# Crossed block order for the first up-projection stream of layer 0, with k-by-k interleaving of its opening pieces on the tensor engine

A Trainium2 kernel in raw Bass, reviewed for correctness before it was run.

## The reference

~~~python
import math
import jax, jax.numpy as jnp
from jax import lax
import numpy as np
D_MODEL = 2048
BATCH = 1
SEQ = 256
DEPTH = 2
N_MIXERS = 2
N_ATTN_LAYERS = (DEPTH + 1) // 2
N_SSM_LAYERS = DEPTH // 2
N_HEADS = 16
HEAD_DIM = D_MODEL // N_HEADS
DILATED_GROUPS = ((128, 1), (512, 4), (2048, 16))
N_DGROUPS = len(DILATED_GROUPS)
ATTN_BLOCK = 128
QK_COLS = N_DGROUPS * N_HEADS * HEAD_DIM
V_COLS = N_HEADS * HEAD_DIM
ATTN_IN_COLS = 2 * QK_COLS + V_COLS
SSM_GROUP = 16
SSM_NGROUPS = D_MODEL // SSM_GROUP
SSM_STATE = 64
STEP_MIN = 0.001
STEP_MAX = 0.1
D_FF = 5632
CONV_W = 3
EPS = 1e-6
kernel_name = "hybrid_dilated_attn_s5_convffn_adaln"
def rms_norm(x, g):
    xf = x.astype(jnp.float32)
    y = xf * lax.rsqrt(jnp.mean(xf * xf, axis=-1, keepdims=True) + EPS)
    return (y * g.astype(jnp.float32)).astype(x.dtype)
def alibi_slopes():
    return 2.0 ** (-8.0 * jnp.arange(1, N_HEADS + 1, dtype=jnp.float32) / N_HEADS)
def dilated_branch(q, k, v, window, dilation):
    B, T, H, dh = q.shape
    blk = ATTN_BLOCK
    span = window // dilation
    L = -(-T // dilation)
    nb = -(-L // blk)
    Lp = nb * blk
    Tp = Lp * dilation
    def to_classes(a):
        a = jnp.pad(a, ((0, 0), (0, Tp - T), (0, 0), (0, 0)))
        a = a.reshape(B, Lp, dilation, H, dh).transpose(0, 2, 1, 3, 4)
        return a.reshape(B, dilation, nb, blk, H, dh)
    def with_prev(a):
        prev = jnp.pad(a, ((0, 0), (0, 0), (1, 0), (0, 0), (0, 0), (0, 0)))[:, :, :-1]
        return jnp.concatenate([prev, a], axis=3)
    qb = to_classes(q)
    kk = with_prev(to_classes(k))
    vv = with_prev(to_classes(v))
    s = jnp.einsum('brnqhc,brnkhc->brnhqk', qb, kk,
                   preferred_element_type=jnp.float32) * (HEAD_DIM ** -0.5)
    qi = jnp.arange(blk)[:, None]
    kj = jnp.arange(2 * blk)[None, :]
    dist = blk + qi - kj
    nidx = jnp.arange(nb)[:, None, None]
    valid = (dist >= 0) & (dist <= span) & (nidx * blk + kj - blk >= 0)
    bias = -alibi_slopes()[:, None, None] * (dist * dilation).astype(jnp.float32)
    s = jnp.where(valid[:, None], s + bias, -jnp.inf)
    m = jnp.max(s, axis=-1, keepdims=True)
    e = jnp.exp(s - m)
    den = jnp.sum(e, axis=-1, keepdims=True)
    lse = (m + jnp.log(den))[..., 0]
    p = e / den
    o = jnp.einsum('brnhqk,brnkhc->brnqhc', p, vv.astype(jnp.float32))
    o = o.reshape(B, dilation, Lp, H, dh).transpose(0, 2, 1, 3, 4).reshape(B, Tp, H, dh)[:, :T]
    lse = lse.transpose(0, 1, 2, 4, 3).reshape(B, dilation, Lp, H).transpose(0, 2, 1, 3)
    lse = lse.reshape(B, Tp, H)[:, :T]
    return o, lse
def dilated_attention(h, w_in, w_out):
    B, T, _ = h.shape
    proj = h @ w_in
    q, k, v = jnp.split(proj, [QK_COLS, 2 * QK_COLS], axis=-1)
    q = q.reshape(B, T, N_DGROUPS, N_HEADS, HEAD_DIM)
    k = k.reshape(B, T, N_DGROUPS, N_HEADS, HEAD_DIM)
    v = v.reshape(B, T, N_HEADS, HEAD_DIM)
    outs, lses = [], []
    for g, (window, dilation) in enumerate(DILATED_GROUPS):
        o, l = dilated_branch(q[:, :, g], k[:, :, g], v, window, dilation)
        outs.append(o)
        lses.append(l)
    wts = jax.nn.softmax(jnp.stack(lses, axis=0), axis=0)
    o = sum(wts[g][..., None] * outs[g] for g in range(N_DGROUPS))
    return o.reshape(B, T, V_COLS).astype(h.dtype) @ w_out
def _ssm_combine(left, right):
    a1r, a1i, b1r, b1i = left
    a2r, a2i, b2r, b2i = right
    return (a2r * a1r - a2i * a1i,
            a2r * a1i + a2i * a1r,
            a2r * b1r - a2i * b1i + b2r,
            a2r * b1i + a2i * b1r + b2i)
def _s5_core(ug, lb_re, lb_im, bb_re, bb_im, c_re, c_im):
    T = ug.shape[0]
    bu_re = jnp.einsum('tgc,gpc->tgp', ug, bb_re)
    bu_im = jnp.einsum('tgc,gpc->tgp', ug, bb_im)
    ar = jnp.broadcast_to(lb_re, (T,) + lb_re.shape)
    ai = jnp.broadcast_to(lb_im, (T,) + lb_im.shape)
    _, _, xr, xi = lax.associative_scan(_ssm_combine, (ar, ai, bu_re, bu_im), axis=0)
    return jnp.einsum('tgp,gcp->tgc', xr, c_re) - jnp.einsum('tgp,gcp->tgc', xi, c_im)
def s5_mixer(h, w_in, log_step, a_re, a_im, b_re, b_im, c_re, c_im, d_skip, w_gate, w_out):
    B, T, _ = h.shape
    f32 = jnp.float32
    u = (h @ w_in).astype(f32)
    ug = u.reshape(B, T, SSM_NGROUPS, SSM_GROUP)
    step = jnp.exp(log_step.astype(f32))[:, None]
    lr, li = a_re.astype(f32), a_im.astype(f32)
    mag = jnp.exp(lr * step)
    ang = li * step
    lb_re = mag * jnp.cos(ang)
    lb_im = mag * jnp.sin(ang)
    nr, ni = lb_re - 1.0, lb_im
    den = lr * lr + li * li
    coef_re = ((nr * lr + ni * li) / den)[..., None]
    coef_im = ((ni * lr - nr * li) / den)[..., None]
    br, bi = b_re.astype(f32), b_im.astype(f32)
    bb_re = coef_re * br - coef_im * bi
    bb_im = coef_re * bi + coef_im * br
    cr, ci = c_re.astype(f32), c_im.astype(f32)
    y = lax.map(lambda us: _s5_core(us, lb_re, lb_im, bb_re, bb_im, cr, ci), ug)
    y = y.reshape(B, T, D_MODEL) + d_skip.astype(f32) * u
    g = jax.nn.gelu(y).astype(h.dtype)
    g = g * jax.nn.sigmoid(g @ w_gate)
    return g @ w_out
def conv_ffn(h, w_up, conv_w, conv_b, w_down):
    T = h.shape[1]
    a = h @ w_up
    ap = jnp.pad(a, ((0, 0), (CONV_W - 1, 0), (0, 0)))
    a = conv_b + sum(conv_w[j] * ap[:, j:j + T] for j in range(CONV_W))
    gate, up = jnp.split(a, 2, axis=-1)
    return (jax.nn.silu(gate) * up) @ w_down
def setup_inputs(seed: int = 0) -> dict:
    key = jax.random.key(seed)
    ks = iter(jax.random.split(key, 32))
    f32 = jnp.float32
    def nrm(shape, std):
        return std * jax.random.normal(next(ks), shape, f32)
    D, F, G, P, C = D_MODEL, D_FF, SSM_NGROUPS, SSM_STATE, SSM_GROUP
    NA, NB = N_ATTN_LAYERS, N_SSM_LAYERS
    x = nrm((BATCH, SEQ, D), 1.0)
    c = nrm((BATCH, D), 1.0)
    ada_w = nrm((DEPTH, D, 6 * D), 0.3 * D ** -0.5)
    ada_b = nrm((DEPTH, 6 * D), 0.01)
    norm1_g = 1.0 + nrm((DEPTH, D), 0.05)
    norm2_g = 1.0 + nrm((DEPTH, D), 0.05)
    attn_w_in = nrm((NA, D, ATTN_IN_COLS), D ** -0.5)
    attn_w_out = nrm((NA, V_COLS, D), V_COLS ** -0.5)
    ssm_w_in = nrm((NB, D, D), D ** -0.5)
    ssm_log_step = jax.random.uniform(next(ks), (NB, G), f32,
                                      minval=math.log(STEP_MIN), maxval=math.log(STEP_MAX))
    ssm_a_re = -0.5 * jnp.exp(nrm((NB, G, P), 0.05))
    ssm_a_im = jnp.pi * jnp.arange(P, dtype=f32) + nrm((NB, G, P), 0.01)
    ssm_b_re = nrm((NB, G, P, C), (2.0 * C) ** -0.5)
    ssm_b_im = nrm((NB, G, P, C), (2.0 * C) ** -0.5)
    ssm_c_re = nrm((NB, G, C, P), P ** -0.5)
    ssm_c_im = nrm((NB, G, C, P), P ** -0.5)
    ssm_d = nrm((NB, D), 0.5)
    ssm_w_gate = nrm((NB, D, D), D ** -0.5)
    ssm_w_out = nrm((NB, D, D), D ** -0.5)
    ffn_w_up = nrm((DEPTH, D, 2 * F), D ** -0.5)
    ffn_conv_w = nrm((DEPTH, CONV_W, 2 * F), CONV_W ** -0.5)
    ffn_conv_b = nrm((DEPTH, 2 * F), 0.01)
    ffn_w_down = nrm((DEPTH, F, D), F ** -0.5)
    final_norm_g = 1.0 + nrm((D,), 0.05)
    return {"x": x, "c": c, "ada_w": ada_w, "ada_b": ada_b,
            "norm1_g": norm1_g, "norm2_g": norm2_g,
            "attn_w_in": attn_w_in, "attn_w_out": attn_w_out,
            "ssm_w_in": ssm_w_in, "ssm_log_step": ssm_log_step,
            "ssm_a_re": ssm_a_re, "ssm_a_im": ssm_a_im,
            "ssm_b_re": ssm_b_re, "ssm_b_im": ssm_b_im,
            "ssm_c_re": ssm_c_re, "ssm_c_im": ssm_c_im,
            "ssm_d": ssm_d, "ssm_w_gate": ssm_w_gate, "ssm_w_out": ssm_w_out,
            "ffn_w_up": ffn_w_up, "ffn_conv_w": ffn_conv_w, "ffn_conv_b": ffn_conv_b,
            "ffn_w_down": ffn_w_down, "final_norm_g": final_norm_g}
def reference(x, c, ada_w, ada_b, norm1_g, norm2_g, attn_w_in, attn_w_out,
              ssm_w_in, ssm_log_step, ssm_a_re, ssm_a_im, ssm_b_re, ssm_b_im,
              ssm_c_re, ssm_c_im, ssm_d, ssm_w_gate, ssm_w_out,
              ffn_w_up, ffn_conv_w, ffn_conv_b, ffn_w_down, final_norm_g):
    cs = jax.nn.silu(c)
    for i in range(DEPTH):
        j = i // N_MIXERS
        mod = (cs @ ada_w[i] + ada_b[i])[:, None, :]
        sh1, sc1, g1, sh2, sc2, g2 = jnp.split(mod, 6, axis=-1)
        h = rms_norm(x, norm1_g[i]) * (1.0 + sc1) + sh1
        if i % N_MIXERS == 0:
            mix = dilated_attention(h, attn_w_in[j], attn_w_out[j])
        else:
            mix = s5_mixer(h, ssm_w_in[j], ssm_log_step[j], ssm_a_re[j], ssm_a_im[j],
                           ssm_b_re[j], ssm_b_im[j], ssm_c_re[j], ssm_c_im[j],
                           ssm_d[j], ssm_w_gate[j], ssm_w_out[j])
        x = x + g1 * mix
        h = rms_norm(x, norm2_g[i]) * (1.0 + sc2) + sh2
        x = x + g2 * conv_ffn(h, ffn_w_up[i], ffn_conv_w[i], ffn_conv_b[i], ffn_w_down[i])
    return rms_norm(x, final_norm_g)
_drawn_inputs = setup_inputs
def setup_inputs(seed=0):
    import zlib
    import numpy as np
    out = dict(_drawn_inputs(seed))
    spreads = {}
    factors = {'ada_b': 5.044,
     'norm1_g': 8.0,
     'norm2_g': 4.524,
     'ssm_log_step': 64.0,
     'ssm_a_re': 64.0,
     'ssm_a_im': 64.0,
     'ssm_b_re': 64.0,
     'ssm_b_im': 64.0,
     'ssm_c_re': 64.0,
     'ssm_c_im': 64.0,
     'ssm_w_gate': 8.0,
     'ffn_conv_b': 8.0}
    for name, (base, spread) in spreads.items():
        noise = np.random.default_rng([zlib.crc32(name.encode()), seed]).standard_normal(out[name].shape)
        drawn = base * np.exp(spread * noise) if base else spread * noise
        out[name] = __import__('jax').numpy.asarray(drawn.astype(out[name].dtype))
    for name, factor in factors.items():
        out[name] = (out[name] * factor).astype(out[name].dtype)
    return out
~~~

## The kernel before

This version passed the check below.

Parts that the change does not touch are left out, as marked.

~~~python
import functools
import math
from contextlib import ExitStack
import numpy as np
import concourse.bass as bass
from concourse import mybir
F32 = mybir.dt.float32
F32R = mybir.dt.float32r
I32 = mybir.dt.int32
ALU = mybir.AluOpType
ACT = mybir.ActivationFunctionType
AX = mybir.AxisListType
P = 128
D = 2048
T = 256
KT = D // P
HEADS = 16
GROUPS = ((128, 1), (512, 4), (2048, 16))
NG = len(GROUPS)
SCALE = P ** -0.5
F = 5632
FB = F // P
HALF = FB // 2
EPS = 1e-6
SG, SC, SP_ = 128, 16, 64
TILES = SG * SP_ // P
NEG = -1e30
PIECE = 8
HI_FIRST, LO_FIRST = 4, 4
LAG = 4
RAW = 8
S5_RAW = 4
MODW = 1024
FIRST_PARTS = (0, 2, 1, 3)
EARLY, EARLY_STEPS = 9, 21
HELD = ("qkv0", "qkv1")
MODB = MODW // P
ADA = 4
WIDE = {"qkv", "ssm_out", "up1a", "up1a_end", "down1a", "up1b", "up1b_end",
        "down1b"}
CHUNK = 4
NCH = T // CHUNK
class Stream:
    def __init__(self, name, base, blocks_before, slots, uses, count, pieces, ring, tight, ada, sum_due, take_due,
                 crossed):
        self.base, self.block0, self.count, self.pieces = base, blocks_before, count, pieces
# ... lines 47 to 67 left out
def plan():
    streams, uses, base, blocks = {}, [0] * RAW, 0, 0
    last_ring = RAW
    two = [(0, PIECE, False), (PIECE, PIECE, True)]
    down = [(0, 8, False), (8, 7, False), (15, 7, True)]
    def add(name, count, nblocks, parts, ring=RAW, ada=None, sum_due=None, take_due=None,
            crossed=0):
        nonlocal base, blocks, last_ring
        pieces = [(b, *p) for p in parts for b in range(crossed)]
        pieces += [(b, *p) for b in range(crossed, nblocks) for p in parts]
        s = Stream(name, base, blocks, None, uses, count, pieces, ring, min(ring, last_ring), ada, sum_due, take_due,
                   crossed)
        streams[name] = s
        base += count * s.length
        blocks += count * s.blocks
        for j in range(ring):
            uses[j] += count * (s.length // ring)
        last_ring = ring
        return s
    spread = lambda n, steps, s0=0: {s0 + s: [(0, k) for k in range(n) if k * steps // n == s] for s in range(steps)}
    add("qkv0", 1, 28, [(0, PIECE, True)], ring=7)
    add("qkv1", 1, 28, [(PIECE, PIECE, True)], ring=7, sum_due=28 + 10, take_due=28 + 13,
        ada=(4, {10 + 2 * k: [(0, k)] for k in range(8)}))
    add("qkv", 6, 14, two, ring=7, ada=(5, spread(16, 24), {j: [(-1, 8 + j)] if j < 8 else [(0, j - 8)]
                                                           for j in range(24)}))
    add("attn_out", 1, 16, two)
    add("up0a", 3, 12, two, ada=(11, spread(16, 20, 4), spread(16, 17, 7)), sum_due=24, take_due=27)
    add("up0a_end", 1, 8, two, ada=(14, {4 + k: [(0, k)] for k in range(12)}), sum_due=22, take_due=25)
    add("down0a", 1, 16, down, ada=(15, {j: [(-1, 12 + j)] for j in range(4)}))
    add("up0b", 3, 12, two, ada=(15, spread(16, 21), spread(16, 15, 6)))
    add("up0b_end", 1, 8, two, ada=(18, spread(16, 16)), sum_due=20, take_due=23)
    add("down0b", 1, 16, down, ada=(19, spread(16, 34, 6)), sum_due=42, take_due=45)
    add("ssm_in", 1, 16, two, ring=S5_RAW)
    add("gate", 1, 16, two, ring=S5_RAW, ada=(20, spread(16, 21, 8)), crossed=4)
    add("ssm_out", 1, 16, two, ada=(21, spread(16, 28)))
    add("up1a", 1, 20, two, ada=(22, spread(16, 36)))
    add("up1a_end", 1, 24, two, ada=(23, spread(16, 36, 4)), sum_due=44, take_due=47)
    add("down1a", 2, 8, down)
    add("up1b", 5, 8, two)
    add("up1b_end", 1, 4, two)
    add("down1b", 2, 8, down)
    return streams
def run_steps(eng, count, length, step, late, done=0, carry=None, keep=False):
    def body(i, first):
        for j in range(length):
            if not first or j >= done:
                step(i, j)
            if first:
# ... lines 116 to 120 left out
            for f in late.get(j, ()):
                f(i)
    carry = carry or {}
    assert all(due < length for due in carry)
    body(0, True)
# ... lines 126 to 148 left out
def build(nc, a, out):
    st = plan()
    ctx = ExitStack()
    with ctx:
        def sb(name, shape, dt=F32):
            return ctx.enter_context(nc.sbuf_tensor(name, [P, *shape], dt))
        def bank(name, shape):
            return ctx.enter_context(nc.psum_tensor(name, [P, *shape], F32))
        def sem(name):
            return ctx.enter_context(nc.semaphore(name))
        with nc.sbuf_tensor("before", [P, 2 * HALF * T + 2 * KT * T], F32) as before:
# ... lines 160 to 273 left out
        proj = [bank("proj0", [512]), bank("proj1", [512])]
        def home(s, b):
            if b < s.crossed:
                return proj[b // 2][:, b % 2 * T:b % 2 * T + T]
# ... lines 278 to 291 left out
        ef_d = nc.dram_tensor("ef_d", [KT, P, 256], F32, kind="Internal").ap()
        cw_d = nc.dram_tensor("cw_d", [KT, P, 4 * 2 * SC], F32, kind="Internal").ap()
        lam_d = nc.dram_tensor("lam_d", [2, KT, CHUNK * 512], F32, kind="Internal").ap()
        lamr_d = nc.dram_tensor("lamr_d", [KT, 2, SC, CHUNK * 512], F32, kind="Internal").ap()
        tab_d = nc.dram_tensor("tab_d", [KT, P, 512], F32, kind="Internal").ap()
        cp_d = nc.dram_tensor("cp_d", [KT, P, 640], F32, kind="Internal").ap()
        bp_d = nc.dram_tensor("bp_d", [KT, P, 512], F32, kind="Internal").ap()
        u_d = nc.dram_tensor("u_d", [KT, P * T], F32, kind="Internal").ap()
# ... lines 300 to 349 left out
        UPS = {"up0a": 0, "up0a_end": 18, "up0b": 22, "up0b_end": 40,
# ... lines 351 to 381 left out
        def _(sp):
# ... lines 383 to 389 left out
            def first_weights(j):
                s = st["qkv0"]
                sp.wait_ge(ada_summed, 21 + j)
                blk, k0, nk, _ = s.pieces[j]
                sp.dma_start(raw[:, j % s.ring, 0:nk * P], a["w_in"][blk // 7, blk % 7][:, k0 * P:(k0 + nk) * P]).then_inc(
                    raw_in[j % s.ring], 16)
            for n in range(2 * KT):
# ... lines 397 to 403 left out
            for j in range(2):
                for e in early_at(j):
                    early_piece(e)
            def weights(name, src, done=0):
                s = st[name]
                def load(i, j):
# ... lines 410 to 414 left out
                    ahead = s.tight if isinstance(i, int) and i == 0 and j < s.ring else s.ring
                    wait(sp, lo_ready, n - ahead + 1)
                    sp.dma_start(raw[:, j % s.ring, 0:nk * P], src(i, blk)[:, k0 * P:(k0 + nk) * P]).then_inc(
                        raw_in[j % s.ring], 16)
                    if s.ada:
                        part0 = s.ada[0]
                        for late_by, k in s.parts_at(i, j):
# ... lines 422 to 426 left out
                            wait(sp, ada_used, KT * (part - 4) + k - ADA + 1)
                            sp.dma_start(ada[:, k % ADA, :], a["ada_w"][i + part0 + late_by, k]).then_inc(
                                ada_in[k % ADA], 16)
                    if name == "qkv0":
# ... lines 431 to 458 left out
        def _(act):
# ... lines 460 to 463 left out
            for dst, src in ((ident, a["ident"]), (mean_w, a["mean_w"]), (mod_b, a["ada_b"]),
                             (gains, a["gains"]), (slopes, a["slopes"]), (own, a["own"]),
                             (not_first, a["not_first"]), (dskip, a["ssm_d"]), (lane, a["lane"])):
                act.dma_start(dst[:], src).then_inc(consts_in, 16)
            act.dma_start(c_raw, a["ssm_c"]).then_inc(consts_in, 16)
            act.wait_ge(x_in, 16)
# ... lines 470 to 488 left out
            def take_root(number):
                nc.scalar.activation(primer[:], ones[:, 0:1], ACT.Sqrt)
                act.wait_ge(norm_link, 5 * number + 1)
                nc.scalar.activation(root, meansq, ACT.Sqrt).then_inc(root_ready, 1)
            def norm(number, layer, shift, k0=0, nk=KT, root_taken=False, following=None):
                if number and not root_taken:
                    take_root(number)
# ... lines 496 to 501 left out
            def block_ready(s, i, b):
                act.wait_ge(piece_done, s.number(i, s.end_of[b]) + 1)
            act.wait_ge(lam_turned, 1)
            nc.scalar.activation(lam_t, lam_ps, ACT.Copy).then_inc(lam_copied, 1)
# ... lines 506 to 511 left out
            def load_rel(i):
                act.wait_ge(block_out, 28 + 3)
                act.dma_start(rel, a["rel"]).then_inc(rel_in, 16)
            def store_lam(i):
# ... lines 516 to 534 left out
            def evacuate(s, i0, hl, m):
                def f(i):
# ... lines 537 to 544 left out
                    if s.wide:
                        nc.scalar.activation(dst, proj[(7 * hl + m) % 2][:, T:2 * T], ACT.Copy).then_inc(q_tail, 1)
                        return
                    nc.scalar.activation(dst, proj[(7 * hl + m) % 2][:, 0:T], ACT.Copy).then_inc(block_out, 1)
                return f
            def hold(b):
                def f(i):
                    block_ready(st["qkv0"], i, b)
                    nc.scalar.activation(partial[b], proj[b % 2][:, 0:T], ACT.Copy).then_inc(block_out, 1)
                return f
            def exponentials(i0, hl):
# ... lines 556 to 567 left out
            def copy_p(i0, hl):
                def f(i):
                    head = 2 * (i + i0) + hl
                    act.wait_ge(p_turned, head + 1)
                    if not i0 and not hl:
                        act.wait_ge(block_out, 28 + 14)
                    wait(act, pv_done, head)
                    nc.scalar.activation(p_t, pturn[:, 0:3 * P],
# ... lines 576 to 609 left out
            over = heads("qkv", 2, {}, carry, True)
            def plain(name, carry=None, keep=False):
                s = st[name]
                late = {}
                if name == "attn_out":
                    def first_taps(i):
                        act.wait_ge(scores_done, HEADS)
                        act.wait_ge(block_out, st["attn_out"].block0)
                        load_taps(0)
                    def factors(n):
# ... lines 620 to 670 left out
            def up(name, layer, carry):
                s = st[name]
                pair0 = UPS[name]
                f0 = pair0 - 44 * layer
                def tail(pl, side):
                    def f(i):
                        pair = pair0 + i * (s.blocks // 2) + pl
                        block_ready(s, i, 2 * pl + side)
                        wait(act, conv2, 2 * (pair - first_wide_pair) + side - 1)
                        nc.scalar.activation(whole[:, side, :], proj[side][:, T:2 * T], ACT.Copy).then_inc(up_tail, 1)
                    return f
                def tap2(pl, side):
                    def f(i):
                        pair = pair0 + i * (s.blocks // 2) + pl
                        fb = f0 + i * (s.blocks // 2) + pl
                        if s.wide:
                            act.wait_ge(block_out, s.block(i, 2 * pl + side) + 1)
                        else:
                            block_ready(s, i, 2 * pl + side)
                        wait(act, gated_ready, pair - 1)
                        nc.scalar.activation(conv[:, pl % 2, side, :], whole[:, side, :] if s.wide else proj[side][:, 0:T],
                                             ACT.Identity,
                                             bias=tap_b[:, fb, side:side + 1],
                                             scale=taps[:, fb, side, 2:3]).then_inc(conv0, 1)
                        if side == 1:
                            if s.wide:
                                act.wait_ge(conv2, 2 * (pair - first_wide_pair) + 1)
                            else:
                                act.wait_ge(block_out, s.block(i, 2 * pl) + 1)
                            nc.scalar.activation(silu[:, pl % 2, :], conv[:, pl % 2, 0, :], ACT.Silu).then_inc(silu_ready, 1)
                    return f
                def act_high(pl):
                    def f(i):
                        pair = pair0 + i * (s.blocks // 2) + pl
                        dst = pair0 % HALF + i * (s.blocks // 2) + pl
                        act.wait_ge(gated_ready, pair + 1)
                        nc.scalar.activation(a_hi[:, dst, :], gated[:, pl % 2, :], ACT.Copy).then_inc(act_hi, 1)
                    return f
                late = {}
                for pl in range(s.blocks // 2):
                    for side in range(2) if s.wide else ():
                        late.setdefault(4 * pl + 4 + 2 * side, []).append(tail(pl, side))
                    late.setdefault(4 * pl + 4 + s.wide, []).append(tap2(pl, 0))
                    late.setdefault(4 * pl + 6 + s.wide, []).append(tap2(pl, 1))
                    late.setdefault(4 * pl + 9, []).append(act_high(pl))
                return run_steps(act, s.count, s.length, high(s), late,
                                 done=(HI_FIRST + 1) * (name in ("up0a", "up1a")), carry=carry, keep=True)
            def load_taps(layer):
                act.dma_start(taps, a["conv_w"][layer]).then_inc(taps_in, 16)
                act.dma_start(tap_b, a["conv_b"][layer]).then_inc(taps_in, 16)
            def ffn(layer):
                act.wait_ge(taps_in, 32 * (layer + 1))
                carry = {}
                for h in "ab":
                    carry = up(f"up{layer}{h}", layer, carry)
                    carry = up(f"up{layer}{h}_end", layer, carry)
                    carry = plain(f"down{layer}{h}", sooner(carry, 4), keep=(h == "a" or layer == 0))
                return carry
            last = [f for due in sorted(over) for f in over[due]]
            key, head0_weights, value, head0_out, numer, weights_out, head1_out = last
            split_first("up0a", plain("attn_out", {0: [key], 1: [head0_weights], 2: [value, head0_out], 3: [numer],
                                                   4: [weights_out, head1_out]}, keep=True))
            norm(1, 0, 3 * KT, following="up0a")
            for q in range(2):
                act.wait_ge(tab_out[q], 16 * KT // 2)
# ... lines 736 to 750 left out
            act.wait_ge(mod_ready, 20)
            act.wait_ge(lo_ready, st["ssm_in"].base)
            load_bp(0)
            load_cp(0)
# ... lines 755 to 761 left out
            def take_u(n):
                def f(i):
                    block_ready(s5, i, n)
                    wait(act, ypre_done, n - 3)
                    nc.scalar.activation(u[:, n % 4], proj[n % 2][:, 0:T].rearrange("p (a j) -> p j a", j=CHUNK),
                                         ACT.Copy).then_inc(block_out, 1)
                    act.wait_ge(block_out, s5.block(i, n) + 1)
                    act.dma_start(u_d[n].rearrange("(p f) -> p f", p=P), u[:, n % 4].rearrange("p a b -> p (a b)")
                                  ).then_inc(u_out, 16)
# ... lines 771 to 811 left out
            def gate(b):
                def f(i):
                    n = i * s.blocks + b
                    block_ready(s, i, b)
                    wait(act, gm_ready, n - 1)
                    nc.scalar.activation(sig[:, b % 2, :], home(s, b), ACT.Sigmoid).then_inc(block_out, 1)
                return f
            def gate_high(b):
# ... lines 820 to 835 left out
        def _(dve):
            V = nc.vector
            links = [0]
            def link(ins):
                links[0] += 1
                ins.then_inc(prep_link, 1)
                dve.wait_ge(prep_link, links[0])
            def exp_small(dst, src, k, r, q):
                magic = 12582912.0
                link(V.tensor_scalar(r, src, -88.2, 89.0, ALU.max, ALU.min))
# ... lines 846 to 856 left out
            def add_piece(v, slot, k, done):
                c = cs[:, k:k + 1]
                if k == 0:
                    V.tensor_scalar(v, ada[:, slot, :], c, None, ALU.mult).then_inc(ada_used, 1)
                else:
                    dve.wait_ge(ada_used, done)
# ... lines 863 to 897 left out
            def tile_low(number, mod_layer, shift, k):
                dve.wait_ge(norm_hi, KT * number + k + 1)
                V.scalar_tensor_tensor(out=h_lo[:, k, :], in0=hf[:, k % 8, :],
                                       scalar=mod[:, mod_layer, shift + k:shift + k + 1],
                                       in1=h_hi[:, k, :].bitcast(F32), op0=ALU.add, op1=ALU.subtract).then_inc(norm_lo, 1)
            def tiles(number, mod_layer, shift, k0, nk):
                dve.wait_ge(rstd_out, number + 1)
                for k in range(k0, k0 + nk):
# ... lines 906 to 922 left out
            def first_scale(half):
                ks = slice(half * KT // 2, (half + 1) * KT // 2)
                dve.wait_ge(mod_ready, 2 * half + 2)
                V.scalar_tensor_tensor(out=hscale[:, ks], in0=mod[:, 0, KT:2 * KT][:, ks], scalar=1.0,
                                       in1=gains[:, 0, ks], op0=ALU.add, op1=ALU.mult).then_inc(scale_made, 1)
                dve.wait_ge(scale_made, half + 1)
            def take_mod(part, done):
# ... lines 930 to 932 left out
            def low(s):
                def f(i, j):
                    _, _, nk, _ = s.pieces[j]
                    dve.wait_ge(hi_ready, s.number(i, j) + 1)
                    V.tensor_tensor(w_lo[:, j % LAG, 0:nk * P], raw[:, j % s.ring, 0:nk * P],
                                    w_hi[:, j % LAG, 0:nk * P].bitcast(F32), ALU.subtract).then_inc(lo_ready, 1)
                    if s.ada:
                        part = ada_part_done(s.name) + i
                        for late_by, k in s.parts_at(i, j):
                            p = part + late_by
                            if k == 0:
                                if s.name == "qkv1":
                                    dve.wait_ge(prep_done, 1)
                                else:
                                    wait(dve, mod_summed, 0 if s.name == "qkv" and isinstance(i, int) else p - 4)
                                if s.name == "gate":
                                    dve.wait_ge(g_lo, KT)
# ... lines 950 to 968 left out
            R = lambda k: prep[:, k, :]
# ... lines 970 to 1084 left out
            def join(b):
                def f(i):
# ... lines 1087 to 1089 left out
                    else:
                        wait(dve, scores_done, head - 1)
                    dve.wait_ge(block_out, 28 + b)
                    dve.wait_ge(piece_done, 28 + b + 1)
                    V.tensor_tensor(v_t if m == 6 else qk[:, head % 2, m, :], proj[b % 2][:, 0:T], partial[b], ALU.add
                                    ).then_inc(block_out, 1)
                return f
            def gather(s, i0, hl, m):
                def f(i):
                    b = 7 * hl + m
                    dst = v_t if m == 6 else qk[:, hl, m, :]
                    dve.wait_ge(q_tail, 14 * (i + i0 - 2) + b + 1)
                    V.tensor_tensor(dst, proj[b % 2][:, 0:T], dst, ALU.add).then_inc(block_out, 1)
                return f
            def softmax(i0, hl):
# ... lines 1105 to 1205 left out
            def b_powers(n):
# ... lines 1207 to 1217 left out
                return f
            def residual(name, layer, gate, carry=None, keep=False):
                s = st[name]
                late = {}
                ready = 6 if name == "attn_out" else 12 if layer == 0 else 18 if name == "ssm_out" else 24
                def add(b):
                    def f(i):
                        k = i * s.blocks + b
                        if b == 0:
                            dve.wait_ge(mod_ready, ready)
                        dve.wait_ge(piece_done, s.number(i, s.end_of[b]) + 1)
                        g = mod[:, layer, bass.ds(gate + k, 1)]
                        if s.wide:
# ... lines 1231 to 1233 left out
                        V.scalar_tensor_tensor(out=x[:, k, :], in0=proj[b % 2][:, 0:T], scalar=g, in1=x[:, k, :],
                                               op0=ALU.mult, op1=ALU.add).then_inc(block_out, 1)
                        if isinstance(k, int) and k == KT - 1 and name not in ("down0a", "down1a"):
                            dve.wait_ge(block_out, s.block(i, b) + 1)
                            V.tensor_tensor(last_square[:], x[:, k, :], x[:, k, :], ALU.mult).then_inc(last_squared, 1)
                    return f
# ... lines 1240 to 1252 left out
            def up(name, layer, carry):
# ... lines 1254 to 1256 left out
                late = {}
                def join_halves(pl, side):
                    def f(i):
                        pair = pair0 + i * (s.blocks // 2) + pl
                        dve.wait_ge(up_tail, 2 * (pair - first_wide_pair) + side + 1)
                        V.tensor_tensor(whole[:, side, :], proj[side][:, 0:T], whole[:, side, :], ALU.add
                                        ).then_inc(block_out, 1)
                    return f
                def taps10(pl, side):
                    def f(i):
                        pair = pair0 + i * (s.blocks // 2) + pl
                        fb = f0 + i * (s.blocks // 2) + pl
                        cv = conv[:, pl % 2, side, :]
                        def tap(k):
                            return taps[:, fb, side, k:k + 1]
                        dve.wait_ge(conv0, 2 * pair + side + 1)
                        src, made = (whole[:, side], conv2) if s.wide else (proj[side], block_out)
                        V.scalar_tensor_tensor(out=cv[:, 1:T], in0=src[:, 0:T - 1], scalar=tap(1), in1=cv[:, 1:T],
                                               op0=ALU.mult, op1=ALU.add).then_inc(conv1, 1)
                        dve.wait_ge(conv1, 2 * pair + side + 1)
                        V.scalar_tensor_tensor(out=cv[:, 2:T], in0=src[:, 0:T - 2], scalar=tap(0), in1=cv[:, 2:T],
                                               op0=ALU.mult, op1=ALU.add).then_inc(made, 1)
                        if side == 1:
                            if s.wide:
                                dve.wait_ge(conv2, 2 * (pair - first_wide_pair) + 2)
                            else:
                                dve.wait_ge(block_out, s.block(i, 2 * pl + 1) + 1)
                            dve.wait_ge(silu_ready, pair + 1)
                            wait(dve, act_lo, pair - 1)
                            V.tensor_tensor(gated[:, pl % 2, :], silu[:, pl % 2, :], cv, ALU.mult).then_inc(gated_ready, 1)
                    return f
                for pl in range(s.blocks // 2):
                    for side in range(2):
                        if s.wide:
                            late.setdefault(4 * pl + 4 + 2 * side, []).append(join_halves(pl, side))
                        late.setdefault(4 * pl + 4 + 2 * side + s.wide, []).append(taps10(pl, side))
                take_parts(s, late)
                return run_steps(dve, s.count, s.length, low(s), late,
                                 done=LO_FIRST * (name in ("up0a", "up1a")), carry=carry, keep=True)
            def ffn(layer):
                dve.wait_ge(taps_in, 32 * (layer + 1))
                carry = {}
                for h in "ab":
                    carry = up(f"up{layer}{h}", layer, carry)
                    carry = up(f"up{layer}{h}_end", layer, carry)
                    carry = residual(f"down{layer}{h}", layer, 5 * KT, carry, keep=(h == "a" or layer == 0))
                return carry
            last = [f for due in sorted(over) for f in over[due]]
            key, taken, value, head0_low, scores_in, sums_in, head1_low = last
            split_first("up0a", residual("attn_out", 0, 2 * KT, {0: [key], 1: [taken], 2: [value, head0_low, scores_in], 3: [sums_in],
                                                                4: [head1_low]}, keep=True))
            dve.wait_ge(tab_out[0], 16 * KT // 2)
# ... lines 1309 to 1369 left out
            def gate(b):
                def f(i):
                    n = i * s.blocks + b
                    dve.wait_ge(block_out, s.block(i, b) + 1)
                    dve.wait_ge(gf_ready, n + 1)
                    wait(dve, gg_lo, n - 1)
# ... lines 1376 to 1387 left out
        def _(pool):
            G = nc.gpsimd
# ... lines 1390 to 1406 left out
            R = lambda k: prep[:, k, :]
# ... lines 1408 to 1468 left out
            run_steps(pool, s.count, s.length, lambda i, j: None, late)
            def residual(name, norm_number, carry=None, keep=False):
                s = st[name]
                late = {}
                def sq(b):
                    def f(i):
                        k = i * s.blocks + b
                        if isinstance(k, int) and k == KT - 1:
                            return
                        pool.wait_ge(block_out, s.block(i, b) + 1)
                        square_step(k, norm_number)
                    return f
                if norm_number:
                    for b in range(s.blocks):
                        late.setdefault(s.end_of[b] + 4, []).append(sq(b))
                return run_steps(pool, s.count, s.length, lambda i, j: None, late, carry=carry, keep=keep)
            def up(name, carry):
                s = st[name]
                pair0 = UPS[name]
                late = {}
                def low_act(pl):
                    def f(i):
                        pair = pair0 + i * (s.blocks // 2) + pl
                        dst = pair0 % HALF + i * (s.blocks // 2) + pl
                        pool.wait_ge(act_hi, pair + 1)
                        G.tensor_tensor(a_lo[:, dst, :], gated[:, pl % 2, :], a_hi[:, dst, :].bitcast(F32),
                                        ALU.subtract).then_inc(act_lo, 1)
                    return f
                for pl in range(s.blocks // 2):
                    late.setdefault(4 * pl + 9, []).append(low_act(pl))
                return run_steps(pool, s.count, s.length, lambda i, j: None, late, carry=carry, keep=True)
            def ffn(layer, norm_number):
                carry = {}
                for h in "ab":
                    carry = up(f"up{layer}{h}", carry)
                    carry = up(f"up{layer}{h}_end", carry)
                    carry = residual(f"down{layer}{h}", norm_number if h == "b" else 0, carry, keep=(h == "a"))
            residual("attn_out", 1)
            ffn(0, 2)
            s = s5 = st["ssm_in"]
            late = {}
            def magnitudes(n):
                def f(i):
                    wait(pool, scanned, 2 * (n - 1))
                    G.tensor_tensor(magt[:, n % 2], mag[:, 4 * n:4 * n + 4].unsqueeze(2).broadcast_to([P, 4, NCH]),
# ... lines 1514 to 1530 left out
            late = {}
            def whole(b):
                def f(i):
                    n = i * s.blocks + b
# ... lines 1535 to 1540 left out
                    n = i * s.blocks + b
                    pool.wait_ge(gg_hi, n + 1)
                    G.tensor_tensor(h_lo[:, n, :], gmul[:, b % 2, :], h_hi[:, n, :].bitcast(F32),
                                    ALU.subtract).then_inc(gg_lo, 1)
                return f
            for b in range(s.blocks):
                late.setdefault(s.end_of[b] + 3, []).append(whole(b))
                late.setdefault(s.end_of[b] + 6, []).append(gate_low(b))
            carry = run_steps(pool, s.count, s.length, lambda i, j: None, late, carry=sooner(carry, 2), keep=True)
            residual("ssm_out", 3, carry)
            ffn(1, 4)
        @block.tensor
        def _(pe):
            mm = nc.tensor.matmul
            def products(s, hi, lo, ready, cross=False):
                def piece(i, j, signals, cut_at=None, rest=False):
                    b, k0, nk, last = s.pieces[j]
                    n = s.number(i, j)
                    held = s.name in HELD
                    first = isinstance(i, int) and i == 0 and b == 0
                    if k0 == 0 or held:
                        wait(pe, block_out, s.block(i, b) - (1, 2, 2, 3, 2, 1)[min(b, 5) if s.crossed else 0])
                    pe.wait_ge(lo_ready, n + 1)
                    o = home(s, b)
                    carries, rides = b < s.crossed and b % 2 == 0, b < s.crossed and b % 2 == 1
                    both = proj[b % 2][:, :]
                    hl = a_hl if hi is a_hi else h_hl
                    for k in range(cut_at if rest else k0, cut_at if cut_at and not rest else k0 + nk):
                        if first:
                            ready(k + 1)
                        w = slice((k - k0) * P, (k - k0 + 1) * P)
                        end = last and k == k0 + nk - 1
                        if s.wide:
                            if end:
                                mm(o, w_lo[:, j % LAG, w], hi[:, k, :], start=False, stop=False)
                            ins = mm(both, w_hi[:, j % LAG, w], hl[:, k].rearrange("p c t -> p (c t)"), start=(k == 0),
                                     stop=end)
                            if not end:
                                ins = mm(o, w_lo[:, j % LAG, w], hi[:, k, :], start=False, stop=False)
                            continue
                        mm(o, w_hi[:, j % LAG, w], hi[:, k, :], start=(k == (k0 if held else 0) and not rides), stop=False)
                        mm(o, w_hi[:, j % LAG, w], lo[:, k, :], start=False, stop=False)
                        ins = mm(o, w_lo[:, j % LAG, w], hi[:, k, :], start=False, stop=end and not carries)
                    if signals:
                        ins.then_inc(piece_done, signals)
                def f(i, j):
                    if cross == "heads" and isinstance(i, int) and i == 0 and j in (1, 2, 3):
                        if j == 1:
                            piece(i, 2, 0)
                        for n in (1, 3) if j > 1 else ():
                            piece(i, n, 0 if j == 2 else 2 if n == 1 else 1, HEADS - 2, j == 3)
                    elif cross and isinstance(i, int) and i == 0 and j in (1, 2):
                        piece(i, 3 - j, 2 * (j - 1))
                    else:
                        piece(i, j, 1)
                return f
            def sum_part(v, done, *sources):
                for sem_, value in sources:
                    pe.wait_ge(sem_, value)
                wait(pe, mod_ready, done)
                for c in range(MODB):
                    for q in range(4):
                        ins = mm(mod_ps[32 * q:32 * q + 32, c:c + 1], v[:, c * P + 32 * q:c * P + 32 * q + 32], ones[:, 0:1],
                                 start=True, stop=True)
                ins.then_inc(mod_summed, 1)
            def sum_parts(s, late):
                if s.own_part:
                    before = ada_part_done(s.name)
                    def f(i):
                        if s.name.startswith("qkv"):
                            pe.wait_ge(v_ready, turned_for_sum(s.name, i))
                        sum_part(sums_of(s), before + i, (ada_used, KT * (before + i - 4) + KT))
                    late.setdefault(s.sum_due, []).append(f)
            def mean(number):
                if number:
# ... lines 1616 to 1619 left out
                for b in range(2):
                    ins = mm(mean_ps[:, b:b + 1], sumsq[:, b * P:(b + 1) * P], mean_w[:, 0:1], start=True, stop=not number)
                    if number:
                        ins = mm(mean_ps[:, b:b + 1], last_square[:, b * P:(b + 1) * P], mean_w[:, 0:1], start=False,
# ... lines 1624 to 1670 left out
            def scores(i0, hl):
                def f(i):
                    head = 2 * (i + i0) + hl
                    pe.wait_ge(block_out, 7 * head + 35)
                    wait(pe, s_biased, 2 * head)
                    for g in range(NG):
# ... lines 1677 to 1695 left out
            def values(i0, hl):
                def f(i):
# ... lines 1698 to 1701 left out
                    mm(pout[:, 0:T], v_sb[:, 0, :], p_t[:, 0:T], start=True, stop=False)
                    mm(pout[:, P:T], v_sb[:, 1, :], p_t[:, T:T + P], start=False, stop=True).then_inc(pv_done, 1)
                return f
            s = st["qkv0"]
# ... lines 1706 to 1728 left out
            compare()
            def stream(name, hi, lo, ready, cross=False, carry=None, keep=False):
                s = st[name]
                late = {}
# ... lines 1733 to 1771 left out
            def outputs(n):
                def f(i):
                    pe.wait_ge(kd_made, n + 1)
                    pe.wait_ge(cw_made, n + 1)
                    pe.wait_ge(x_made, n + 1)
                    pe.wait_ge(block_out, s5.block(i, n) + 1)
                    wait(pe, ypre_done, n - 1)
                    y = y_ps[n % 2]
# ... lines 1780 to 1800 left out
_OUT = (P, KT, T)
def kernel(**inputs):
# ... lines 1803 to 1808 left out
    L = v["ada_w"].shape[0]
# ... lines 1810 to 1849 left out
    arrays["slopes"] = np.tile(slope.astype(np.float32), (P, 1))
    p = np.arange(P)
    arrays["own"] = (p[:, None] // SC == np.arange(8)[None, :]).astype(np.float32)
    arrays["not_first"] = np.tile((np.arange(NCH) > 0).astype(np.float32), (P, 1))
# ... lines 1854 to 1858 left out
    for name, m in arrays.items():
        maps["in_" + name] = m = np.ascontiguousarray(m)
        aps[name] = nc.dram_tensor("in_" + name, m.shape, F32, kind="ExternalInput").ap()
    out = nc.dram_tensor("out", _OUT, F32, kind="ExternalOutput").ap()
# ... lines 1863 to 1866 left out
~~~

## The change

The first up-projection, after the layer-0 norm that follows attention, consumes normalised tiles as they appear, so the tensor engine idles while it waits for them. The change gives `up0a` the crossed layout that `gate` already uses. The first halves of four blocks run before any second half, with blocks 0 and 1 sharing bank `proj0` and blocks 2 and 3 sharing `proj1`. On the first trip the two opening pieces are interleaved k by k, so each fresh tile feeds two blocks. The schedules on the other engines move from fixed offsets to `s.end_of`, and the convolution taps read through `home`.

~~~diff
--- before.py
+++ after.py
@@ -90,9 +90,9 @@
         ada=(4, {10 + 2 * k: [(0, k)] for k in range(8)}))
     add("qkv", 6, 14, two, ring=7, ada=(5, spread(16, 24), {j: [(-1, 8 + j)] if j < 8 else [(0, j - 8)]
                                                            for j in range(24)}))
     add("attn_out", 1, 16, two)
-    add("up0a", 3, 12, two, ada=(11, spread(16, 20, 4), spread(16, 17, 7)), sum_due=24, take_due=27)
+    add("up0a", 3, 12, two, ada=(11, spread(16, 20, 4), spread(16, 17, 7)), sum_due=24, take_due=27, crossed=4)
     add("up0a_end", 1, 8, two, ada=(14, {4 + k: [(0, k)] for k in range(12)}), sum_due=22, take_due=25)
     add("down0a", 1, 16, down, ada=(15, {j: [(-1, 12 + j)] for j in range(4)}))
     add("up0b", 3, 12, two, ada=(15, spread(16, 21), spread(16, 15, 6)))
     add("up0b_end", 1, 8, two, ada=(18, spread(16, 16)), sum_due=20, take_due=23)
@@ -687,9 +687,9 @@
                             act.wait_ge(block_out, s.block(i, 2 * pl + side) + 1)
                         else:
                             block_ready(s, i, 2 * pl + side)
                         wait(act, gated_ready, pair - 1)
-                        nc.scalar.activation(conv[:, pl % 2, side, :], whole[:, side, :] if s.wide else proj[side][:, 0:T],
+                        nc.scalar.activation(conv[:, pl % 2, side, :], whole[:, side, :] if s.wide else home(s, 2 * pl + side),
                                              ACT.Identity,
                                              bias=tap_b[:, fb, side:side + 1],
                                              scale=taps[:, fb, side, 2:3]).then_inc(conv0, 1)
                         if side == 1:
@@ -709,11 +709,11 @@
                 late = {}
                 for pl in range(s.blocks // 2):
                     for side in range(2) if s.wide else ():
                         late.setdefault(4 * pl + 4 + 2 * side, []).append(tail(pl, side))
-                    late.setdefault(4 * pl + 4 + s.wide, []).append(tap2(pl, 0))
-                    late.setdefault(4 * pl + 6 + s.wide, []).append(tap2(pl, 1))
-                    late.setdefault(4 * pl + 9, []).append(act_high(pl))
+                    late.setdefault(s.end_of[2 * pl] + 3 + s.wide, []).append(tap2(pl, 0))
+                    late.setdefault(s.end_of[2 * pl + 1] + 3 + s.wide, []).append(tap2(pl, 1))
+                    late.setdefault(s.end_of[2 * pl + 1] + 6, []).append(act_high(pl))
                 return run_steps(act, s.count, s.length, high(s), late,
                                  done=(HI_FIRST + 1) * (name in ("up0a", "up1a")), carry=carry, keep=True)
             def load_taps(layer):
                 act.dma_start(taps, a["conv_w"][layer]).then_inc(taps_in, 16)
@@ -1269,9 +1269,9 @@
                         cv = conv[:, pl % 2, side, :]
                         def tap(k):
                             return taps[:, fb, side, k:k + 1]
                         dve.wait_ge(conv0, 2 * pair + side + 1)
-                        src, made = (whole[:, side], conv2) if s.wide else (proj[side], block_out)
+                        src, made = (whole[:, side], conv2) if s.wide else (home(s, 2 * pl + side), block_out)
                         V.scalar_tensor_tensor(out=cv[:, 1:T], in0=src[:, 0:T - 1], scalar=tap(1), in1=cv[:, 1:T],
                                                op0=ALU.mult, op1=ALU.add).then_inc(conv1, 1)
                         dve.wait_ge(conv1, 2 * pair + side + 1)
                         V.scalar_tensor_tensor(out=cv[:, 2:T], in0=src[:, 0:T - 2], scalar=tap(0), in1=cv[:, 2:T],
@@ -1288,9 +1288,9 @@
                 for pl in range(s.blocks // 2):
                     for side in range(2):
                         if s.wide:
                             late.setdefault(4 * pl + 4 + 2 * side, []).append(join_halves(pl, side))
-                        late.setdefault(4 * pl + 4 + 2 * side + s.wide, []).append(taps10(pl, side))
+                        late.setdefault(s.end_of[2 * pl + side] + 3 + s.wide, []).append(taps10(pl, side))
                 take_parts(s, late)
                 return run_steps(dve, s.count, s.length, low(s), late,
                                  done=LO_FIRST * (name in ("up0a", "up1a")), carry=carry, keep=True)
             def ffn(layer):
@@ -1494,9 +1494,9 @@
                         G.tensor_tensor(a_lo[:, dst, :], gated[:, pl % 2, :], a_hi[:, dst, :].bitcast(F32),
                                         ALU.subtract).then_inc(act_lo, 1)
                     return f
                 for pl in range(s.blocks // 2):
-                    late.setdefault(4 * pl + 9, []).append(low_act(pl))
+                    late.setdefault(s.end_of[2 * pl + 1] + 6, []).append(low_act(pl))
                 return run_steps(pool, s.count, s.length, lambda i, j: None, late, carry=carry, keep=True)
             def ffn(layer, norm_number):
                 carry = {}
                 for h in "ab":
@@ -1552,21 +1552,24 @@
         @block.tensor
         def _(pe):
             mm = nc.tensor.matmul
             def products(s, hi, lo, ready, cross=False):
-                def piece(i, j, signals, cut_at=None, rest=False):
+                def piece(i, j, signals, cut_at=None, rest=False, only=None):
                     b, k0, nk, last = s.pieces[j]
                     n = s.number(i, j)
                     held = s.name in HELD
                     first = isinstance(i, int) and i == 0 and b == 0
-                    if k0 == 0 or held:
+                    opening = only is None or only == k0
+                    if (k0 == 0 or held) and opening:
                         wait(pe, block_out, s.block(i, b) - (1, 2, 2, 3, 2, 1)[min(b, 5) if s.crossed else 0])
-                    pe.wait_ge(lo_ready, n + 1)
+                    if opening:
+                        pe.wait_ge(lo_ready, n + 1)
                     o = home(s, b)
                     carries, rides = b < s.crossed and b % 2 == 0, b < s.crossed and b % 2 == 1
                     both = proj[b % 2][:, :]
                     hl = a_hl if hi is a_hi else h_hl
-                    for k in range(cut_at if rest else k0, cut_at if cut_at and not rest else k0 + nk):
+                    ks = range(cut_at if rest else k0, cut_at if cut_at and not rest else k0 + nk)
+                    for k in ks if only is None else (only,):
                         if first:
                             ready(k + 1)
                         w = slice((k - k0) * P, (k - k0 + 1) * P)
                         end = last and k == k0 + nk - 1
@@ -1588,10 +1591,15 @@
                         if j == 1:
                             piece(i, 2, 0)
                         for n in (1, 3) if j > 1 else ():
                             piece(i, n, 0 if j == 2 else 2 if n == 1 else 1, HEADS - 2, j == 3)
-                    elif cross and isinstance(i, int) and i == 0 and j in (1, 2):
-                        piece(i, 3 - j, 2 * (j - 1))
+                    elif (cross is True or s.crossed) and isinstance(i, int) and i == 0 and j < (2 if s.crossed else 3):
+                        other = 1 if s.crossed else 2
+                        for k in range(PIECE) if j == 0 else ():
+                            piece(i, 0, k == PIECE - 1, only=k)
+                            piece(i, other, s.crossed and k == PIECE - 1, only=k)
+                        if j == 2:
+                            piece(i, 1, 2)
                     else:
                         piece(i, j, 1)
                 return f
             def sum_part(v, done, *sources):
~~~

## The check

The check is the build for the chip, then a run in the instruction-level simulator with its race detector on. The run must end, and the outputs must be finite and agree with the reference within bounds. The ways it can end:

A. it passes
B. a data race: two accesses to the same memory (SBUF, PSUM or DRAM) that nothing orders, a PSUM bank conflict among them
C. a semaphore race: a wait that different increments can meet, or an increment or clear that is not ordered with a wait and can change what the wait sees
D. deadlock or hang: instructions wait on each other for ever, whether the build finds the cycle, the simulator stops, or the run times out
E. NaN or inf turns up in an output or on the way
F. wrong values: finite, but they differ from the reference by more than the check allows
G. a read of memory that was never written or still holds another tile's data, or an access out of bounds
H. the build refuses the kernel: no space, an operand or instruction that the hardware rules do not allow, or a check of the builder such as low-precision accumulation
I. the chip stops the program with an error

## The review, before the run

**Schedule offsets.** For uncrossed streams `end_of[b]` should be 2b+1. Then `end_of[2*pl]+3` is 4pl+4, `end_of[2*pl+1]+3` is 4pl+6, and `end_of[2*pl+1]+6` is 4pl+9. All three match the old offsets, so those streams keep their timing.

**Matmul waits on `block_out`.** Take n0 as a trip's first block.
- The tuple `(1, 2, 2, 3, 2, 1)` gives n0-1 for blocks 0 and 1, and n0 for blocks 2 and 3. It gives n0+2 for block 4 and n0+4 for block 5.
- Each value means the bank's previous occupants are evacuated. This also holds on trips 1 and 2, where blocks 10 and 11 of the previous trip come before.

**Accumulation bits.** Block 0 at k=0 starts and clears the bank's bits. Block 1 rides with `start=False` and overwrites its clear half. The k-by-k interleave keeps that order. Safe.

**`piece_done`.**
- Crossed: pieces 0 and 1 each signal once, at k=7.
- Uncrossed with `cross is True`: piece 0 adds 1 and piece 1 adds 2, as before. `w_hi` and `w_lo` hold four slots, so two resident pieces fit.
- The increment is a Python bool, which should act as 1.

**Conv, silu and gated slots.** Six pairs per trip keep the parity. `gated_ready >= pair-1` and `act_lo >= pair-1` still guard reuse. With crossed steps, pair 0 finishes near step 8 and pair 1 near step 10. `act_high` falls at 11 and 13. No cycle appears in `up0a`: four highs and four lows are prepared before the norm.

**Gate also takes the new branch.** Tensor-engine step 0 now needs `lo_ready` for piece 1, which the vector engine supplies in its step 1 unless it is prepared earlier. If a vector item carried into step 0 of `gate` waits for `outputs(n)` carried into the tensor engine's step 0, that is a deadlock. The carried schedule is not shown, so this stays open.

**Bank sharing between readers: the least trusted place.** Before the change, block 0 sat in `proj[0]` and block 1 in `proj[1]`. The scalar engine could read one while the vector engine read the other. Now both are halves of `proj0`.
- Scalar `tap2(0,0)` reads `proj0[:, 0:T]` and increments `conv0`.
- Vector `taps10(0,0)` waits on `conv0 >= 1` and reads `proj0[:, 0:T]` in two instructions. Only the second increments `block_out`.
- Scalar `tap2(0,1)` then waits on `block_ready` and `gated_ready >= pair-1`. Neither depends on `taps10(0,0)`. It reads `proj0[:, T:2T]` straight away.
- The wait that would order them, `act.wait_ge(block_out, s.block(i, 2 * pl) + 1)`, comes after that read and protects only the `Silu`.

So scalar and vector reads of one bank, on all 128 partitions, are unordered. Blocks 2 and 3 repeat this in `proj1`, on all three trips. `high(8)` gives no order either, because it depends on a piece that needs only earlier lows.

The Trainium skill's "PSUM — Partial Sum Buffer" says two different engines may not use the same bank and quadrant at once. Reads against reads and disjoint columns are included.

`gate` does not establish this case, because only the scalar engine reads its `home` region. The wide path is ordered too: `join_halves` waits for `up_tail`.

**Tensor write against scalar read.** Block 0 ends at piece 4 and piece 5 writes the same bank. This is safe only if `end_of[0]` is taken as the pair's end. The missing stop on carrying blocks and the passing `gate` suggest that it is.

**Values.** `home` returns the right half and the AP slices match. The arithmetic is unchanged and no unwritten read appears.

The main doubt is whether the detector counts two readers of a bank as a conflict.

A 0.30, B 0.48, C 0.02, D 0.13, E 0.01, F 0.02, G 0.01, H 0.02, I 0.01

Forecast: B.

## The result

The version failed with a data race.

~~~text
PsumBankConflict: PSUM bank conflict (core 0): DVE READ(proj0) and the earlier Activation READ(proj0) both use PSUM bank 0, partitions 0-31, and nothing orders them: the earlier instruction is Activation instruction #568 and engine DVE is only synchronized with Activation instructions through #567. Two engines may not access one 2048-byte PSUM bank within the same 32-partition quadrant at the same time, reads included and whether or not their bytes overlap (here partitions 0-127 on Activation and 0-127 on DVE): the bank is one single-ported RAM per partition and the hardware does not arbitrate. On trn2 the NEFF runs to completion and NRT reports TRAINIUM_NC_ERROR_TYPE_PSUM_COLLISION (NRT_EXEC_COMPLETED_WITH_ERR, code 1004), a colliding read can return corrupted data and a colliding Activation or DVE write is mostly dropped; measured for every pairing of a PE write, an Activation read or write and a DVE read or write in one block, clean across quadrants and across banks. Order the two with a semaphore wait, or put them on different banks. (neuron-cc's scheduler fences such pairs, in a pass concourse does not run; Tile serializes the accesses to each PSUM bank.)
Prior Instruction I-3978 : ACT Activation wait:S[piece_done]>=262 out=[dt.float32@work_set+2656:[[6016, 128], [1, 256]]] in=[dt.float32@proj0_set+256:[[512, 128], [1, 256]], dt.float32@work_set+2313:[[6016, 128], [1, 1]], dt.float32@work_set+2053:[[6016, 128], [1, 1]], 0] func=ActivationFunctionType.Identity  update:S[conv0]++1
Current Instruction I-9646 : DVE TensorScalarPtr wait:S[conv0]>=1 out=[dt.float32@work_set+2401:[[6016, 128], [1, 255]]] in=[dt.float32@proj0_set:[[512, 128], [1, 255]], dt.float32@work_set+2049:[[6016, 128], [1, 1]], dt.float32@work_set+2401:[[6016, 128], [1, 255]]] op0=AluOpType.mult reverse0=False op1=AluOpType.add reverse1=False apply_transpose=False is_tensor_scalar_addr=False is_scalar_tensor_tensor=True is_tensor_tensor_scan=False negate_second_output=False  update:S[conv1]++1
~~~

## The repair

A later version passed the same check. Against the failing version:

~~~diff
--- before.py
+++ after.py
@@ -1263,19 +1263,19 @@
                                         ).then_inc(block_out, 1)
                     return f
                 def taps10(pl, side):
                     def f(i):
                         pair = pair0 + i * (s.blocks // 2) + pl
                         fb = f0 + i * (s.blocks // 2) + pl
                         cv = conv[:, pl % 2, side, :]
                         def tap(k):
                             return taps[:, fb, side, k:k + 1]
-                        dve.wait_ge(conv0, 2 * pair + side + 1)
+                        dve.wait_ge(conv0, 2 * pair + (2 if 2 * pl < s.crossed else side + 1))
                         src, made = (whole[:, side], conv2) if s.wide else (home(s, 2 * pl + side), block_out)
                         V.scalar_tensor_tensor(out=cv[:, 1:T], in0=src[:, 0:T - 1], scalar=tap(1), in1=cv[:, 1:T],
                                                op0=ALU.mult, op1=ALU.add).then_inc(conv1, 1)
                         dve.wait_ge(conv1, 2 * pair + side + 1)
                         V.scalar_tensor_tensor(out=cv[:, 2:T], in0=src[:, 0:T - 2], scalar=tap(0), in1=cv[:, 2:T],
                                                op0=ALU.mult, op1=ALU.add).then_inc(made, 1)
                         if side == 1:
                             if s.wide:
                                 dve.wait_ge(conv2, 2 * (pair - first_wide_pair) + 2)
~~~

## Why

The change gives `up0a` `crossed=4`. For `b < s.crossed`, `home` returns `proj[b // 2][:, b % 2 * T:b % 2 * T + T]`, so blocks 0 and 1 are the two halves of `proj0`, and blocks 2 and 3 the two halves of `proj1`. Before the change the taps read `proj[side]`, so the two sides of a pair lay in different banks. One engine could then work on side 0 while the other worked on side 1.

The synchronisation in `tap2` and `taps10` was left as it was for separate banks. In code order, for pair 0:

- Scalar engine, `tap2(0, 0)`: reads `proj0[:, 0:T]` and raises `conv0` to 1.
- Scalar engine, `tap2(0, 1)`: waits for block 1 (its value for `gated_ready`, `pair - 1`, is -1 here), reads `proj0[:, T:2T]` and raises `conv0` to 2.
- Vector engine, `taps10(0, 0)`: waits for `conv0` at `2 * pair + side + 1` = 1, then reads `proj0[:, 0:T-1]` and `proj0[:, 0:T-2]`.

The vector read therefore follows the first scalar read only. In the other direction, `wait(act, gated_ready, pair - 1)` concerns earlier pairs. The wait on `block_out` in `if side == 1:` stands after the scalar read of block 1, so it orders the `Silu` and what follows, not that read. Neither read is ordered with the other.

The message names exactly these two instructions. The streams before `up0a` have 28 + 28 + 6·28 + 32 = 256 pieces. Block 1 ends with piece 5 of `up0a`, so its wait is 256 + 5 + 1 = 262, the printed `wait:S[piece_done]>=262`. That instruction's input is `proj0_set+256`, the second half of the bank. The vector instruction waits `S[conv0]>=1`, reads from `proj0_set` with 255 columns and updates `conv1`, which makes it the first instruction of `taps10(0, 0)`. The vector engine is ordered through Activation #567, and the conflicting read is #568. This fits #567 being `tap2(0, 0)`, but the numbering itself is not shown.

The repair is one line: `dve.wait_ge(conv0, 2 * pair + (2 if 2 * pl < s.crossed else side + 1))`. For `pl` 0 and 1 of `up0a`, side 0 now waits until both `tap2` reads of the pair are done. The pair's two scalar reads of the shared bank then precede the pair's vector reads of it. Side 1 already waited for that value. Uncrossed pairs and uncrossed streams keep `side + 1`.

This is a real ordering by a completion semaphore, so it cures the fault and does not merely silence the check. The passing run shows no deadlock from it, and `tap2(0, 1)` itself waits on nothing that `taps10(0, 0)` of the same pair produces before it increments `conv0`. The price is that side 0's taps cannot overlap side 1's scalar read.

Nothing else differs in the repaired version. The crossed layout, the k-by-k interleave, the new branch for `gate` and the `end_of` offsets are therefore compatible with a pass. The failing run reports one pair only. That blocks 2 and 3, and the later trips, had the same fault follows from the code and from the repair's condition, not from a separate report. What the repair costs in time is not shown.

## On a chip

Yes, it can do harm on a chip. The Trainium skill's "PSUM — Partial Sum Buffer" reports a scalar read against a vector read of one bank and quadrant raising the collision error in every measured execute of a campaign that made the two streams overlap, disjoint columns included, with status 1004 and mostly wrong data in the colliding readers. Whether the two reads of this kernel would overlap in time on hardware was not run.

## The review in hindsight

The forecast was right, and the review named the pair of instructions that the tool printed. The deciding step was to follow `home` into the two consumers and to notice that the wait on `block_out` "comes after that read and protects only the `Silu`". It had already set out the opposite direction, the wait for `conv0 >= 1`, which covers only the first scalar read.

One real weakness is the closing doubt "whether the detector counts two readers of a bank as a conflict". The review had just cited a page that includes reads against reads, and the bank, partitions and missing wait were all established. Leaving 0.30 on a pass was more caution than that argument needed.

The question about the tensor engine writing block 1 while the scalar engine reads block 0 was answered by inference from the missing stop on carrying blocks and the passing `gate`. The deadlock in `gate` was left open. The later version passed with both pieces of code unchanged, so neither fails this check.

## What to carry to other kernels

When a layout change moves two PSUM regions from separate banks into one bank, recheck every pair of engines that touch either region, reads against reads included, even where the columns are disjoint. For each pair, find the wait that stands before the access. A wait a line later in the same function orders only what follows it. Another user of the same layout is a precedent only if the same set of engines reads the bank there: in `gate` only the scalar engine is shown reading `home`.
